# A change to a kernel

A Trainium2 kernel in Tile for eight cores. Each change is traced through the code before it is run; then its result is given, and at the end why.

## The inputs

From the reference program:

~~~python
D_MODEL = 2048
BATCH = 1
SEQ = 256
DEPTH = 1
CHUNK = 64
EPS = 1e-6
GMLP_BLOCK = 128
GMLP_WIDTH = D_MODEL // 2
GMLP_GROUPS = 8
GMLP_GROUP_DIM = GMLP_WIDTH // GMLP_GROUPS
HEAD_DIM = 64
N_Q_HEADS = 16
N_KV_HEADS = 4
GQA_GROUP = N_Q_HEADS // N_KV_HEADS
WINDOW = 128
WINDOW_CHUNKS = WINDOW // CHUNK
Q_WIDTH = N_Q_HEADS * HEAD_DIM
KV_WIDTH = N_KV_HEADS * HEAD_DIM
N_BUCKETS = 32
MAX_DISTANCE = 128
D_FF = 4 * D_MODEL
CONV_WIDTH = 3
OFF_U = 0
OFF_V = OFF_U + GMLP_WIDTH
OFF_Q = OFF_V + GMLP_WIDTH
OFF_K = OFF_Q + Q_WIDTH
OFF_KV = OFF_K + KV_WIDTH
OFF_GA = OFF_KV + KV_WIDTH
OFF_GB = OFF_GA + D_MODEL
IN_COLS = OFF_GB + D_MODEL
kernel_name = "hybrid_gmlp_swa_sink_block"
_drawn_inputs = setup_float32
def setup_float32(seed: int = 0) -> dict:
    key = jax.random.key(0)
    ks = jax.random.split(key, 20)
    f32 = jnp.float32
    nrm = lambda k, shp, sc: jax.random.normal(k, shp, f32) * sc
    return {
        "x": nrm(ks[0], (BATCH, SEQ, D_MODEL), 1.0),
        "ln_pre_mix": 1.0 + nrm(ks[1], (D_MODEL,), 0.05),
        "w_in": nrm(ks[2], (D_MODEL, IN_COLS), D_MODEL ** -0.5),
        "ln_v_g": 1.0 + nrm(ks[3], (GMLP_WIDTH,), 0.05),
        "ln_v_b": nrm(ks[4], (GMLP_WIDTH,), 0.02),
        "w_spatial": nrm(ks[5], (GMLP_GROUPS, GMLP_BLOCK, GMLP_BLOCK), GMLP_BLOCK ** -0.5),
        "b_spatial": 1.0 + nrm(ks[6], (GMLP_GROUPS, GMLP_BLOCK), 0.1),
        "rel_bias": nrm(ks[7], (N_BUCKETS, N_Q_HEADS), 0.2),
        "sinks": nrm(ks[8], (N_Q_HEADS,), 0.5),
        "w_a_out": nrm(ks[9], (GMLP_WIDTH, D_MODEL), GMLP_WIDTH ** -0.5),
        "w_b_out": nrm(ks[10], (Q_WIDTH, D_MODEL), Q_WIDTH ** -0.5),
        "w_o": nrm(ks[11], (D_MODEL, D_MODEL), D_MODEL ** -0.5),
        "ln_post_mix": 1.0 + nrm(ks[12], (D_MODEL,), 0.05),
        "ln_pre_ffn": 1.0 + nrm(ks[13], (D_MODEL,), 0.05),
        "w_up": nrm(ks[14], (D_MODEL, 2 * D_FF), D_MODEL ** -0.5),
        "conv_w": nrm(ks[15], (CONV_WIDTH, 2 * D_FF), CONV_WIDTH ** -0.5),
        "w_down": nrm(ks[16], (D_FF, D_MODEL), D_FF ** -0.5),
        "ln_post_ffn": 1.0 + nrm(ks[17], (D_MODEL,), 0.05),
    }
def setup_float32(seed=0):
    import zlib
    import numpy as np
    out = dict(_drawn_inputs(seed))
    spreads = {}
    factors = {'ln_v_b': 5.617, 'sinks': 8.0}
    for name, (base, spread) in spreads.items():
        noise = np.random.default_rng([zlib.crc32(name.encode()), seed]).standard_normal(out[name].shape)
        drawn = base * np.exp(spread * noise) if base else spread * noise
        out[name] = __import__('jax').numpy.asarray(drawn.astype(out[name].dtype))
    for name, factor in factors.items():
        out[name] = (out[name] * factor).astype(out[name].dtype)
    return out
def setup_inputs():
    return {k: jnp.asarray(v).astype(jnp.bfloat16) for k, v in setup_float32(0).items()}
~~~

## The kernel

This version passes the check below. Lines that stand in the diff are not repeated here, as marked.

~~~python
import contextlib
import numpy as np
import ml_dtypes
import concourse.bass as bass
from concourse import mybir
ALL = ("core_a", "core_b", "hbm")
G = [list(range(8))]
A = mybir.AluOpType
F = mybir.ActivationFunctionType
AX = mybir.AxisListType
BF = mybir.dt.bfloat16
F32 = mybir.dt.float32
EPS = 1e-6
D = 2048
DS = bass.ds
_RUNS = (
    [(15, 37), (14, 27), (13, 18), (12, 14), (11, 9), (10, 7), (9, 4), (8, 4)]
    + [(b, 1) for b in range(7, -1, -1)]
    + [(b, 1) for b in range(17, 24)]
    + [(24, 4), (25, 4), (26, 7), (27, 9), (28, 14), (29, 18)]
)
def input_shard_spec():
    return {
        "w_a_out": (None, ALL),
        "w_b_out": (None, ALL),
        "w_o": (None, ALL),
        "w_down": (None, ALL),
        "ln_v_g": (ALL,),
        "ln_v_b": (ALL,),
        "w_spatial": (ALL, None, None),
        "b_spatial": (ALL, None),
        "rel_bias": (None, ALL),
        "sinks": (ALL,),
        "ln_post_mix": (ALL,),
        "ln_post_ffn": (ALL,),
    }
def _one_hot():
    t = np.zeros((32, 192), np.float32)
    i = 0
    for b, n in _RUNS:
        t[b, i : i + n] = 1.0
        i += n
    assert i == 191
    return t.astype(ml_dtypes.bfloat16)
def kernel(tc, ins, outs):
    nc = tc.nc
    V, S, PE, PO, SP = nc.vector, nc.scalar, nc.tensor, nc.gpsimd, nc.sync
    x = ins["x"][0]
    out = outs[0][0]
    with contextlib.ExitStack() as es:
        cp = es.enter_context(tc.sbuf_pool(name="const", bufs=1))
        wp = es.enter_context(tc.sbuf_pool(name="w", bufs=1))
        rp = es.enter_context(tc.sbuf_pool(name="remote", bufs=1))
        tp = es.enter_context(tc.sbuf_pool(name="tmp", bufs=1))
        pp = es.enter_context(tc.psum_pool(name="ps", bufs=1))
        def pf():
            return pp.tile([128, 512], F32, name="pf", tag="ps", bufs=8)
        def pb():
            return pp.tile([128, 1024], BF, name="pb", tag="ps", bufs=8)
        def after(late, early):
            tc.add_manual_dep(
                late.ins, early.ins.name, mybir.DependencyInfo(mybir.DependencyClass.Sync, mybir.DependencyReason.DATA),
                reason="keeps the exchange ahead in the DMA queues",
            )
        st_ln = rp.tile([128, 8, 4], F32, name="st_ln")
        br_a = rp.tile([128, 8, 256], BF, name="br_a")
        br_b = rp.tile([128, 8, 256], BF, name="br_b")
        mg = [rp.tile([128, 8, 2, 128], BF, name=f"mg{h}") for h in range(2)]
        mp = [rp.tile([128, 8, 2, 128], BF, name=f"mp{h}") for h in range(2)]
        st_m = [rp.tile([128, 8, 3], F32, name=f"st_m{h}") for h in range(2)]
        st_y = [rp.tile([128, 8, 1], F32, name=f"st_y{h}") for h in range(2)]
        act = [rp.tile([128, 8, 256], BF, name=f"act{t}") for t in range(4)]
        remote = [st_ln, br_a, br_b, *mg, *mp, *st_m, *st_y, *act]
        act = act + [br_a, br_b] + [m[:].rearrange("p r j f -> p r (j f)") for m in mg]
        of = [m[:].rearrange("p r j f -> p r (j f)") for m in mp]
        bufs = dict(st_ln=st_ln, br_a=br_a, br_b=br_b)
        for h in range(2):
            bufs.update({f"mg{h}": mg[h], f"mp{h}": mp[h], f"st_m{h}": st_m[h], f"st_y{h}": st_y[h], f"of{h}": of[h]})
        for t in range(8):
            bufs[f"act{t}"] = act[t]
        cc = es.enter_context(
            tc.collective(replica_groups=G, shared_outs=[t[:] for t in remote], sems=len(bufs))
        )
        sem_of = dict(zip(bufs, cc.sems))
        def gather(name, src, pattern="R p f -> S p R f"):
            dst = bufs[name][:]
            inc = cc.remote_dma_broadcast_einops(dst, src, remote_sem=sem_of[name], repeat=pattern)
# ... lines 88 to 99 stand in the diff
            SP.dma_start(out=xn[:, :, c * 512 : (c + 1) * 512], in_=xr[:, :, c * 512 : (c + 1) * 512])
        warm = cp.tile([128, 1], F32, name="warm")
        V.memset(warm[:], 0.0)
        S.activation(out=warm[:], in_=warm[:], func=F.Gelu_apprx_tanh)
        pid = SP.partition_id()
        win = ins["w_in"].rearrange("(k p) c -> p k c", p=128)
        wv = wp.tile([128, 16, 128], BF, name="wv", tag="w4", bufs=4)
# ... lines 107 to 126 stand in the diff
        SP.dma_start(out=wsn[:], in_=ins["w_spatial"][0])
        lgB = cp.tile([128, 128], BF, name="lgB")
        SP.dma_start(out=lgB[:], in_=ins["ln_v_g"][:].partition_broadcast(128))
# ... lines 130 to 176 stand in the diff
        V.memset(ones[:], 1.0)
        onesf = cp.tile([128, 128], F32, name="onesf")
        V.memset(onesf[:], 1.0)
        nhalf = cp.tile([128, 2], F32, name="nhalf")
        V.memset(nhalf[:], -0.5)
        epsc = cp.tile([128, 1], F32, name="epsc")
        V.memset(epsc[:], EPS)
        rev = cp.tile([128, 128], BF, name="rev")
        PO.memset(rev[:], 0.0)
        for base in (-63, -191):
            PO.affine_select(
                out=rev[:], in_=rev[:], compare_op=A.not_equal, fill=1.0, base=base, pattern=[[1, 128]],
                channel_multiplier=1,
            )
        dk = cp.tile([128, 128], BF, name="dk")
        PO.memset(dk[:], 0.0)
        PO.tensor_copy(dk[0:64, 0:64], idn[0:64, 0:64])
        PO.tensor_copy(dk[0:64, 64:128], idn[0:64, 0:64])
        dv = cp.tile([128, 128], BF, name="dv")
        PO.memset(dv[:], 0.0)
        PO.tensor_copy(dv[64:128, 0:64], idn[64:128, 64:128])
# ... lines 198 to 259 stand in the diff
        V.tensor_scalar(out=rs[:], in0=ss[:], scalar1=1.0 / D, scalar2=EPS, op0=A.mult, op1=A.add)
        PO.tensor_tensor(out=rs[:], in0=rs[:], in1=nhalf[:], op=A.pow)
        def proj(o, w, cols=slice(0, 128), ks=range(16)):
            for k in ks:
                PE.matmul(o, w[:, k, cols], xg1[:, k], start=(k == 0), stop=(k == 15))
        ps_g = [[pf(), pf()], [None, None]]
        proj(ps_g[0][0][:, 0:256], wG[0], slice(0, 128))
# ... lines 267 to 273 stand in the diff
            PE.matmul(ps_r[:, h * 128 : h * 128 + 128], onesf[:], diag[:, h], start=True, stop=True)
        V.tensor_copy(rb[:], ps_r[:, 0:256])
        gt = cp.tile([128, 2, 2, 256], BF, name="gt")
        def gate(i, j):
            z = tp.tile([128, 256], F32, name="z", tag="z", bufs=2)
            V.tensor_tensor(out=z[:], in0=ps_g[i][j][:, 0:256], in1=rb[:], op=A.mult)
# ... lines 280 to 292 stand in the diff
            S.activation(
                out=vz[:, h], in_=ps_v[:, h * 128 : h * 128 + 128], func=F.Gelu_apprx_tanh,
                scale=rs[:, h : h + 1], accum_out=lst[:, 2 * h : 2 * h + 1],
            )
            junk = tp.tile([128, 512], BF, name="junk", tag="c0", bufs=2)
            i_lst = V.tensor_tensor_reduce(
                out=junk[:, 0:128], in0=vz[:, h], in1=vz[:, h], scale=1.0, scalar=0.0, op0=A.mult, op1=A.add,
                accum_out=lst[:, 2 * h + 1 : 2 * h + 2],
            )
# ... lines 302 to 318 stand in the diff
        proj(ps_kv[:, 0:256], wkv)
        kvT = cp.tile([128, 256], BF, name="kvT")
        V.tensor_tensor(out=kvT[:], in0=ps_kv[:, 0:256], in1=rb[:], op=A.mult)
        ps_q = pf()
        proj(ps_q[:, 0:256], wq, ks=range(8))
        ps_k = pf()
        PE.matmul(ps_k[:, 0:256], dk[:], kvT[:], start=True, stop=True)
        kk_ = cp.tile([128, 256], BF, name="kk_")
        V.tensor_copy(kk_[:], ps_k[:, 0:256])
        ps_w = pf()
        for i in range(3):
            PE.matmul(ps_w[:, i * 128 : i * 128 + 128], kvT[:, i * 64 : i * 64 + 128], dv[:], start=True, stop=True)
        vv = cp.tile([128, 3, 128], BF, name="vv")
        V.tensor_copy(vv[:].rearrange("p a b -> p (a b)"), ps_w[:, 0:384])
        wsT = cp.tile([128, 128], BF, name="wsT")
        pt = pb()
        PE.transpose(pt[:, 0:128], wsn[:], idn[:])
        V.tensor_copy(wsT[:], pt[:, 0:128])
        V.memset(wsT[64:128, 0:64], 0.0)
        proj(ps_q[:, 0:256], wq, ks=range(8, 16))
        for h in range(2):
            pr = slice(h * 64, h * 64 + 64)
            V.scalar_tensor_tensor(
                out=qbd[pr, :, h, :], in0=ps_q[pr, 0:256].rearrange("p (c q) -> p c q", c=4), scalar=0.125,
                in1=rb[pr, :].rearrange("p (c q) -> p c q", c=4), op0=A.mult, op1=A.mult,
            )
        ps_u = pf()
        proj(ps_u[:, 0:256], wu_, ks=range(8))
        ps_c = pf()
        for c in range(4):
            lo = 64 * (c - 1)
            z = 64 if c == 0 else 0
            o = ps_c[:, c * 128 + z : c * 128 + 128]
# ... lines 352 to 357 stand in the diff
            out=nm[:, 1:4], in_=ps_c[:, 128:512].rearrange("p (c k) -> p c k", c=3), axis=AX.X, op=A.max
        )
        V.tensor_scalar(out=nm[:], in0=nm[:], scalar1=snf[:], scalar2=-1.0, op0=A.max, op1=A.mult)
        pe = cp.tile([128, 4, 128], BF, name="pe")
        den = cp.tile([128, 4], F32, name="den")
        for c in range(4):
            z = 64 if c == 0 else 0
            S.activation(
                out=pe[:, c, z:128], in_=ps_c[:, c * 128 + z : c * 128 + 128], func=F.Exp, bias=nm[:, c : c + 1],
                accum_out=den[:, c : c + 1],
            )
        esk = cp.tile([128, 4], F32, name="esk")
        S.activation(out=esk[:], in_=nm[:], func=F.Exp, bias=snf[:])
        S.activation(out=warm[:], in_=warm[:], func=F.Gelu_apprx_tanh)
        lsum = cp.tile([128, 4], F32, name="lsum")
        V.tensor_reduce(out=lsum[:], in_=st_ln[:].rearrange("p r s -> p s r"), axis=AX.X, op=A.add)
        mom = cp.tile([128, 4], F32, name="mom")
        V.tensor_scalar(out=mom[:], in0=lsum[:], scalar1=1.0 / 1024, scalar2=None, op0=A.mult)
        mom2 = mom[:].rearrange("p (h s) -> p h s", s=2)
        var = cp.tile([128, 2], F32, name="var")
        V.tensor_tensor(out=var[:], in0=mom2[:, :, 0], in1=mom2[:, :, 0], op=A.mult)
        V.tensor_tensor(out=var[:], in0=mom2[:, :, 1], in1=var[:], op=A.subtract)
        V.tensor_scalar(out=var[:], in0=var[:], scalar1=0.0, scalar2=EPS, op0=A.max, op1=A.add)
        PO.tensor_tensor(out=var[:], in0=var[:], in1=nhalf[:], op=A.pow)
        V.tensor_tensor(out=den[:], in0=den[:], in1=esk[:], op=A.add)
        V.reciprocal(den[:], den[:])
        for c in range(4):
            z = 64 if c == 0 else 0
            V.tensor_scalar(out=pe[:, c, z:128], in0=pe[:, c, z:128], scalar1=den[:, c : c + 1], scalar2=None, op0=A.mult)
        ps_g[1] = [pf(), pf()]
        proj(ps_g[1][0][:, 0:256], wG[1], slice(0, 128), range(8))
        pt = pb()
        PE.transpose(pt[0:64, 0:128], pe[:, 0, 64:128], idn[:])
        for c in range(1, 4):
            PE.transpose(pt[:, c * 128 : c * 128 + 128], pe[:, c], idn[:])
        pT = cp.tile([128, 4, 128], BF, name="pT")
        V.tensor_copy(pT[0:64, 0], pt[0:64, 0:128])
        V.tensor_copy(pT[:, 1:4].rearrange("p a b -> p (a b)"), pt[:, 128:512])
        vln = cp.tile([128, 2, 128], BF, name="vln")
        for h in range(2):
            V.tensor_scalar(
                out=vln[:, h], in0=vz[:, h], scalar1=mom[:, 2 * h : 2 * h + 1], scalar2=var[:, h : h + 1],
                op0=A.subtract, op1=A.mult,
            )
        V.tensor_tensor(out=vln[:], in0=vln[:], in1=lgB[:].unsqueeze(1).to_broadcast([128, 2, 128]), op=A.mult)
        V.tensor_tensor(out=vln[:], in0=vln[:], in1=lbB[:].unsqueeze(1).to_broadcast([128, 2, 128]), op=A.add)
        us = tp.tile([128, 256], F32, name="us", tag="z", bufs=2)
        V.tensor_tensor(out=us[:], in0=ps_u[:, 0:256], in1=rb[:], op=A.mult)
        ug = cp.tile([128, 256], BF, name="ug")
        S.activation(out=ug[:], in_=us[:], func=F.Gelu_apprx_tanh)
        ps_o = pf()
        proj(ps_g[1][0][:, 0:256], wG[1], slice(0, 128), range(8, 12))
        PE.matmul(ps_o[:, 0:128], vv[0:64, 0], pT[0:64, 0], start=True, stop=True)
        for c in range(1, 4):
            PE.matmul(ps_o[:, c * 128 : c * 128 + 128], vv[:, c - 1], pT[:, c], start=True, stop=True)
        proj(ps_g[1][0][:, 0:256], wG[1], slice(0, 128), range(12, 16))
        ps_s = pf()
        for h in range(2):
            o = ps_s[:, h * 128 : h * 128 + 128]
            PE.matmul(o, vln[:, h], wsT[:], start=True, stop=False)
            PE.matmul(o, ones[0:1, :], bsp[:], start=False, stop=True)
        at = cp.tile([128, 256], BF, name="at")
        po4 = ps_o[:].rearrange("p (c h q) -> p c h q", c=4, h=2)
        for h in range(2):
            i_at = V.tensor_copy(
                at[h * 64 : h * 64 + 64].rearrange("p (c q) -> p c q", c=4), po4[h * 64 : h * 64 + 64, :, h]
            )
        gather("br_b", at[:])
# ... lines 426 to 457 stand in the diff
                        PE.matmul(
                            ps_y[h][:, i * 256 + j * 128 : i * 256 + j * 128 + 128],
                            wabo[:, i * 8 + r, j * 128 : j * 128 + 128], brs[i][:, r, h * 128 : h * 128 + 128],
                            start=(r == 0), stop=(r == 7),
                        )
        i_mgl = []
        for h in range(2):
# ... lines 465 to 471 stand in the diff
                    in1=ps_y[h][:, i * 256 : i * 256 + 256].rearrange("p (j r) -> p j r", j=2), op0=A.add, op1=A.mult,
                )
# ... lines 474 to 479 stand in the diff
        S.activation(out=warm[:], in_=warm[:], func=F.Sqrt)
        i_mpl, i_stl = [None, None], [None, None]
        def mix_mm(h, j):
            ps = pf()
            for k in range(16):
                PE.matmul(
                    ps[:, 0:128], wabo[:, 16 + k, j * 128 : j * 128 + 128], mg[h][:, k // 2, k % 2],
                    start=(k == 0), stop=(k == 15),
                )
            return ps
        def mix_out(h, j, ps):
            rw = slice(h * 128, h * 128 + 128)
            i_mpl[h] = V.tensor_scalar(
                out=mpl[h][:, j], in0=ps[:, 0:128], scalar1=g1h[:, 2 + j : 3 + j], scalar2=None, op0=A.mult
            )
            S.mul(am[h][:, j], ps[:, 0:128], g1h[:, j : j + 1])
            S.activation(out=sq[h][:, j, 0], in_=ps[:, 0:128], func=F.Square, scale=0.5)
            V.tensor_tensor(out=sq[h][:, j, 1], in0=am[h][:, j], in1=xoT[:, j, rw], op=A.mult)
            V.tensor_tensor(out=sq[h][:, j, 2], in0=am[h][:, j], in1=am[h][:, j], op=A.mult)
        def mix_stat(h):
            ps = pf()
            for s in range(3):
                for j in range(2):
                    PE.matmul(ps[:, s : s + 1], sq[h][:, j, s], ones[:, 0:1], start=(j == 0), stop=(j == 1))
            stl = tp.tile([128, 3], F32, name="stl", tag="stl", bufs=2)
            i_stl[h] = V.tensor_copy(stl[:], ps[:, 0:3])
            gather(f"st_m{h}", stl[:])
        mix_out(0, 0, mix_mm(0, 0))
        mix_out(0, 1, mix_mm(0, 1))
        gather("mp0", mpl[0][:], "R p j f -> S p R j f")
        p0 = mix_mm(1, 0)
        mix_stat(0)
        p1 = mix_mm(1, 1)
        mix_out(1, 0, p0)
# ... lines 514 to 519 stand in the diff
        sm = [cp.tile([128, 8], F32, name=f"sm{h}") for h in range(2)]
        def h_scale(h):
            s_ = sm[h]
            V.tensor_reduce(out=s_[:, 0:3], in_=st_m[h][:].rearrange("p r s -> p s r"), axis=AX.X, op=A.add)
            S.activation(out=s_[:, 3:4], in_=s_[:, 0:1], func=F.Sqrt, scale=1.0 / D, bias=epsc[:])
            V.reciprocal(s_[:, 4:5], s_[:, 3:4])
            dg = tp.tile([128, 128], BF, name="dg", tag="dg", bufs=2)
            V.tensor_scalar(out=dg[:], in0=idn[:], scalar1=s_[:, 4:5], scalar2=None, op0=A.mult)
            ps = pf()
            PE.matmul(ps[:, 0:128], ones[:], dg[:], start=True, stop=True)
            V.tensor_copy(r1b[h][:], ps[:, 0:128])
        def h_make(h, c):
            hv = hh[:, c * 4 : c * 4 + 4, h * 128 : h * 128 + 128]
            V.tensor_tensor(
                out=hv, in0=mp[h][:, 2 * c : 2 * c + 2].rearrange("p r j f -> p (r j) f"),
                in1=r1b[h][:].unsqueeze(1).to_broadcast([128, 4, 128]), op=A.mult,
            )
            V.tensor_tensor(out=hv, in0=hv, in1=xg2[:, c * 4 : c * 4 + 4, h * 128 : h * 128 + 128], op=A.add)
        def h_scale2(h):
            s_ = sm[h]
            V.scalar_tensor_tensor(
                out=s_[:, 5:6], in0=s_[:, 2:3], scalar=s_[:, 4:5], in1=s_[:, 1:2], op0=A.mult, op1=A.add
            )
            V.tensor_tensor(out=s_[:, 5:6], in0=s_[:, 5:6], in1=s_[:, 1:2], op=A.add)
            V.scalar_tensor_tensor(
                out=s_[:, 5:6], in0=s_[:, 5:6], scalar=s_[:, 4:5], in1=ss[:, h : h + 1], op0=A.mult, op1=A.add
            )
            V.tensor_scalar(out=s_[:, 5:6], in0=s_[:, 5:6], scalar1=0.0, scalar2=None, op0=A.max)
            S.activation(out=s_[:, 6:7], in_=s_[:, 5:6], func=F.Sqrt, scale=1.0 / D, bias=epsc[:])
            V.reciprocal(s_[:, 7:8], s_[:, 6:7])
            dg = tp.tile([128, 128], F32, name="dgf", tag="dgf", bufs=2)
            V.tensor_scalar(out=dg[:], in0=idn[:], scalar1=s_[:, 7:8], scalar2=None, op0=A.mult)
            return dg
        def up_mm(ps, t, rows, ks=range(16)):
# ... lines 554 to 560 stand in the diff
        h_scale(0)
        for c in range(4):
            h_make(0, c)
            for t in range(2):
                up_mm(pre[t], t, slice(0, 128), range(c * 4, c * 4 + 4))
        h_scale(1)
        for c in range(4):
            h_make(1, c)
            for t in range(2):
                up_mm(pre[t], t, slice(128, 256), range(c * 4, c * 4 + 4))
        ps = pf()
        for h in range(2):
            dg = h_scale2(h)
            PE.matmul(ps[:, h * 128 : h * 128 + 128], onesf[:], dg[:], start=True, stop=True)
# ... lines 575 to 584 stand in the diff
            rw = slice(h * 128, h * 128 + 128)
            V.tensor_tensor(
                out=am[h][:], in0=am[h][:], in1=r1b[h][:].unsqueeze(1).to_broadcast([128, 2, 128]), op=A.mult
            )
            V.tensor_tensor(out=am[h][:], in0=am[h][:], in1=xoT[:, :, rw], op=A.add)
            pt = pb()
            for j in range(2):
                PE.transpose(pt[:, j * 128 : j * 128 + 128], am[h][:, j], idn[:])
            V.tensor_copy(x2l[h][:], pt[:, 0:256])
        def up_out(t, ps):
            up = tp.tile([128, 2, 258], BF, name="up", tag="up", bufs=2)
            V.memset(up[:, :, 0:2], 0.0)
            for g in range(2):
                V.tensor_tensor(out=up[:, g, 2:258], in0=ps[g], in1=r2[:], op=A.mult)
            c0 = tp.tile([128, 2, 256], BF, name="c0", tag="c0", bufs=2)
            c1 = tp.tile([128, 2, 256], BF, name="c1", tag="c1", bufs=2)
# ... lines 601 to 607 stand in the diff
                        V.tensor_scalar(
                            out=cx[:, g], in0=up[:, g, i : i + 256], scalar1=prm[:, col : col + 1], scalar2=None,
                            op0=A.mult,
                        )
            V.tensor_tensor(out=c1[:], in0=c1[:], in1=c2[:], op=A.add)
            V.tensor_tensor(out=c0[:], in0=c0[:], in1=c1[:], op=A.add)
            S.activation(out=c1[:, 0], in_=c0[:, 0], func=F.Gelu_apprx_tanh)
            al = tp.tile([128, 256], BF, name="al", tag="al", bufs=3)
            V.tensor_tensor(out=al[:], in0=c1[:, 0], in1=c0[:, 1], op=A.mult)
            gather(f"act{t}", al[:])
        for t in range(8):
            if t < 2:
                up_out(t, [pre[t][g][:, 0:256] for g in range(2)])
            else:
                pst = [pf(), pf()]
                up_mm(pst, t, slice(0, 256))
                if t < 4:
                    resid(t - 2)
                up_out(t, [p[:, 0:256] for p in pst])
        S.activation(out=warm[:], in_=warm[:], func=F.Sqrt)
        for h in range(2):
            rw = slice(h * 128, h * 128 + 128)
            ps = pf()
            for t in range(8):
                for r in range(8):
                    PE.matmul(
                        ps[:, 0:256], act[t][:, r, rw], wd[t][:, r], start=(t == 0 and r == 0),
                        stop=(t == 7 and r == 7),
                    )
            junk = tp.tile([128, 512], BF, name="junk", tag="c0", bufs=2)
            sl = tp.tile([128, 1], F32, name="sl", tag="sl", bufs=2)
            S.activation(out=junk[:, 0:256], in_=ps[:, 0:256], func=F.Square, accum_out=sl[:])
            gather(f"st_y{h}", sl[:])
            yl = tp.tile([128, 256], F32, name="yl", tag="z", bufs=2)
            V.tensor_tensor(out=yl[:], in0=ps[:, 0:256], in1=g3B[:], op=A.mult)
            sy = cp.tile([128, 4], F32, name=f"sy{h}")
            V.tensor_reduce(out=sy[:, 0:1], in_=st_y[h][:].rearrange("p r s -> p s r"), axis=AX.X, op=A.add)
            S.activation(out=sy[:, 1:2], in_=sy[:, 0:1], func=F.Sqrt, scale=1.0 / D, bias=epsc[:])
            V.reciprocal(sy[:, 2:3], sy[:, 1:2])
            ol = tp.tile([128, 256], BF, name="ol", tag="al", bufs=3)
            V.scalar_tensor_tensor(
                out=ol[:], in0=yl[:], scalar=sy[:, 2:3], in1=x2l[h][:], op0=A.mult, op1=A.add
            )
            gather(f"of{h}", ol[:])
            for c, e in enumerate((SP, S)):
                e.dma_start(
                    out=out[h * 128 : h * 128 + 128, c * 1024 : c * 1024 + 1024],
                    in_=of[h][:, c * 4 : c * 4 + 4].rearrange("p r f -> p (r f)"),
                )
~~~

## The check

Each version is built for the chip and then run in the instruction-level simulator with its race detector on. The run must end, and the outputs must be finite and agree with the reference within bounds. A version can fail by a data race, a semaphore race, a deadlock, NaN or inf, wrong values, a read of memory that it has not written, or a refusal by the build. The simulator fills memory that was never written with NaN and refuses most reads of bytes that still belong to an earlier tile. Tile gives a tile its slot at its first write; tiles of one tag take their slots in the order in which the code first writes them, while other ready work may be reordered; a deadlock over slots is found when the kernel is built. The race detector takes semaphore waits and drains, with what follows from them, as order. Queue order serves between TensorE's matmuls and transposes, except in the row-tile case below; on another engine it does not order a compute instruction's write after an earlier compute instruction's read, whatever the distance. It also counts as data races, when nothing orders them, two engines on one PSUM bank and 32-partition quadrant, reads included; two matmuls from different row tiles of one tiling mode into one bank and quadrant; and two Pool instructions in which different Q7 cores both read or both write the same 16 partitions, the cores being counted from each operand's start partition. A wait on an engine's compute instruction covers its earlier compute instructions. Most reads of SBUF or PSUM bytes last written under another tensor's name are refused, padding included.

## Change 1, to the kernel above

~~~diff
--- before.py
+++ after.py
@@ -88,12 +88,14 @@
             cc.wait_inc(sem_of[name], inc, acquire=[dst])
         es.enter_context(tc.manual_schedule())
         idn = cp.tile([128, 128], BF, name="idn")
+        ppid = PO.partition_id()
         PO.memset(idn[:], 0.0)
         PO.affine_select(
             out=idn[:], in_=idn[:], compare_op=A.not_equal, fill=1.0, base=0, pattern=[[-1, 128]], channel_multiplier=1
         )
-        stA = cp.tile([16, 128], BF, name="stA")
-        S.dma_start(out=stA[:], in_=ins["ln_pre_mix"].rearrange("(k p) -> k p", p=128))
+        stA = cp.tile([32, 128], BF, name="stA")
+        S.dma_start(out=stA[0:16, :], in_=ins["ln_pre_mix"].rearrange("(k p) -> k p", p=128))
+        S.dma_start(out=stA[16:32, :], in_=ins["ln_pre_ffn"].rearrange("(k p) -> k p", p=128))
         xn = wp.tile([128, 2, D], BF, name="xn", tag="x_out")
         xr = x.rearrange("(h p) c -> p h c", p=128)
         for c in range(4):
@@ -107,20 +109,26 @@
         wkv = wp.tile([128, 16, 128], BF, name="wkv", tag="w4", bufs=4)
         wq = wp.tile([128, 16, 128], BF, name="wq", tag="w4", bufs=4)
         wu_ = wp.tile([128, 16, 128], BF, name="wu_", tag="w4", bufs=4)
-        wG = [wp.tile([128, 16, 256], BF, name=f"wG{i}", tag="w8", bufs=2) for i in range(2)]
+        wG = [wp.tile([128, 16, 256], BF, name=f"wG{i}", tag="w8", bufs=3) for i in range(2)]
         def load(dst, src, n=2):
             k = dst.shape[1] // n
             return [SP.dma_start(out=dst[:, i * k : i * k + k], in_=src[:, i * k : i * k + k]) for i in range(n)]
-        load(wG[0][:], win[:, :, DS(3584 + pid * 256, 256)])
-        stB = cp.tile([72, 128], BF, name="stB")
-        SP.dma_start(out=stB[0:16, :], in_=ins["ln_pre_ffn"].rearrange("(k p) -> k p", p=128))
-        SP.dma_start(out=stB[16:18, :], in_=ins["ln_post_mix"].rearrange("(k p) -> k p", p=128))
-        SP.dma_start(out=stB[18:20, :], in_=ins["ln_pre_ffn"][DS(pid * 256, 256)].rearrange("(k p) -> k p", p=128))
-        load(wv[:], win[:, :, DS(1024 + pid * 128, 128)])
         relb = cp.tile([32, 2], BF, name="relb")
         SP.dma_start(out=relb[:], in_=ins["rel_bias"][:, :])
         oh = cp.tile([32, 192], BF, name="oh")
         SP.dma_start(out=oh[:], in_=nc.inline_tensor(_one_hot(), name="t5_one_hot")[:, :])
+        load(wG[0][:], win[:, :, DS(3584 + pid * 256, 256)])
+        load(wv[:], win[:, :, DS(1024 + pid * 128, 128)])
+        stB = cp.tile([52, 128], BF, name="stB")
+        SP.dma_start(out=stB[0:2, :], in_=ins["ln_post_mix"].rearrange("(k p) -> k p", p=128))
+        SP.dma_start(out=stB[2:4, :], in_=ins["ln_pre_ffn"][DS(pid * 256, 256)].rearrange("(k p) -> k p", p=128))
+        for i in range(6):
+            (SP if i < 2 else PO).dma_start(
+                out=stB[4 + i * 8 : 12 + i * 8, :],
+                in_=ins["conv_w"][i // 2, DS((i % 2) * 8192 + (pid if i < 2 else ppid) * 1024, 1024)].rearrange(
+                    "(k p) -> k p", p=128
+                ),
+            )
         SP.dma_start(out=wkv[:, :, 0:64], in_=win[:, :, DS(3072 + (pid // 2) * 64, 64)])
         SP.dma_start(out=wkv[:, :, 64:128], in_=win[:, :, DS(3328 + (pid // 2) * 64, 64)])
         wsn = cp.tile([128, 128], BF, name="wsn")
@@ -130,47 +138,47 @@
         lbB = cp.tile([128, 128], BF, name="lbB")
         SP.dma_start(out=lbB[:], in_=ins["ln_v_b"][:].partition_broadcast(128))
         bsp = cp.tile([1, 128], BF, name="bsp")
+        snk = cp.tile([128, 1], BF, name="snk")
+        d_q = load(wq[:], win[:, :, DS(2048 + pid * 128, 128)])
         SP.dma_start(out=bsp[:], in_=ins["b_spatial"][:, :])
-        snk = cp.tile([128, 1], BF, name="snk")
         for h in range(2):
             SP.dma_start(out=snk[h * 64 : h * 64 + 64, :], in_=ins["sinks"][h : h + 1].partition_broadcast(64))
-        d_q = load(wq[:], win[:, :, DS(2048 + pid * 128, 128)])
+        load(wu_[:], win[:, :, DS(pid * 128, 128)])
         xo = cp.tile([128, 2, 256], BF, name="xo")
-        load(wu_[:], win[:, :, DS(pid * 128, 128)])
+        SP.dma_start(out=xo[:], in_=xr[:, :, DS(pid * 256, 256)])
         load(wG[1][:], win[:, :, DS(5632 + pid * 256, 256)], 4)
+        g3B = cp.tile([128, 256], BF, name="g3B")
+        SP.dma_start(out=g3B[:], in_=ins["ln_post_ffn"][:].partition_broadcast(128))
         wabo = wp.tile([128, 32, 256], BF, name="wabo", tag="w16", bufs=3)
         d_wa = load(wabo[:, 0:8], ins["w_a_out"].rearrange("(k p) c -> p k c", p=128))
         d_wb = load(wabo[:, 8:16], ins["w_b_out"].rearrange("(k p) c -> p k c", p=128))
-        for i in range(3):
-            for g in range(2):
-                r0 = 20 + i * 16 + g * 8
-                SP.dma_start(
-                    out=stB[r0 : r0 + 8, :],
-                    in_=ins["conv_w"][i, DS(g * 8192 + pid * 1024, 1024)].rearrange("(k p) -> k p", p=128),
-                )
-        SP.dma_start(out=xo[:], in_=xr[:, :, DS(pid * 256, 256)])
-        g3B = cp.tile([128, 256], BF, name="g3B")
-        SP.dma_start(out=g3B[:], in_=ins["ln_post_ffn"][:].partition_broadcast(128))
         d_wo = load(wabo[:, 16:32], ins["w_o"].rearrange("(k p) c -> p k c", p=128), 4)
         wup = ins["w_up"].rearrange("(k p) c -> p k c", p=128)
         wdn = ins["w_down"].rearrange("(r t p) c -> p t r c", p=128, t=8)
-        wu, wd, d_up, d_dn = [None] * 4, [None] * 8, {}, {}
+        wu, wd, d_up = [None] * 4, [None] * 8, {}
         def load_up(s):
-            wu[s] = wp.tile([128, 2, 16, 256], BF, name=f"wu{s}", tag="w16", bufs=3)
+            if s < 3:
+                w = wp.tile([128, 2, 16, 256], BF, name=f"wu{s}", tag="w16", bufs=3)
+                wu[s] = [w[:, 0], w[:, 1]]
+            else:
+                wu[s] = [wp.tile([128, 16, 256], BF, name=f"wu{s}{g}", tag="w8", bufs=3)[:] for g in range(2)]
             d_up[s] = []
             for kk in range(4):
                 for g in range(2):
                     d_up[s].append(SP.dma_start(
-                        out=wu[s][:, g, kk * 4 : kk * 4 + 4],
+                        out=wu[s][g][:, kk * 4 : kk * 4 + 4],
                         in_=wup[:, kk * 4 : kk * 4 + 4, DS(g * 8192 + s * 256 + pid * 1024, 256)],
                     ))
         def load_dn(t):
             if t < 4:
                 wd[t] = wp.tile([128, 8, 256], BF, name=f"wd{t}", tag="w4", bufs=4)[:]
-            elif t % 2 == 0:
-                w = wp.tile([128, 16, 256], BF, name=f"wd{t}", tag="w8", bufs=2)
+            elif t == 4:
+                w = wp.tile([128, 16, 256], BF, name=f"wd{t}", tag="w8", bufs=3)
                 wd[t], wd[t + 1] = w[:, 0:8], w[:, 8:16]
-            d_dn[t] = load(wd[t], wdn[:, t])
+            elif t == 6:
+                w = wp.tile([128, 2, 16, 256], BF, name=f"wd{t}", tag="w16", bufs=3)
+                wd[t], wd[t + 1] = w[:, 0, 0:8], w[:, 0, 8:16]
+            load(wd[t], wdn[:, t])
         load_up(0)
         load_up(1)
         ones = cp.tile([128, 128], BF, name="ones")
@@ -198,62 +206,65 @@
         PO.tensor_copy(dv[64:128, 64:128], idn[64:128, 64:128])
         qbd = cp.tile([128, 4, 2, 64], BF, name="qbd")
         PO.memset(qbd[:], 0.0)
-        xT = wp.tile([128, 16, 256], BF, name="xT")
-        xg1 = wp.tile([128, 16, 256], BF, name="xg1")
-        xg2 = xT
-        g1c = cp.tile([128, 16], F32, name="g1c")
+        xg1 = wp.tile([128, 16, 256], BF, name="xg1", tag="w8", bufs=3)
+        xg2 = wp.tile([128, 16, 256], BF, name="xg2")
+        gc = cp.tile([128, 32], F32, name="gc")
         pt = pb()
-        PE.transpose(pt[:, 0:16], stA[:], idn[0:16, 0:16])
-        V.tensor_copy(g1c[:], pt[:, 0:16])
-        ssp = cp.tile([128, 2, 4], F32, name="ssp")
-        held = {}
+        PE.transpose(pt[:, 0:32], stA[:], idn[0:32, 0:32])
+        V.tensor_copy(gc[:], pt[:, 0:32])
+        ssp = cp.tile([128, 2, 2], F32, name="ssp")
+        held, bank = {}, {}
+        def x_gain(dst, e, kk, g0):
+            src = held[kk // 4, (kk % 4) // 2][:, (kk % 2) * 256 : (kk % 2) * 256 + 256]
+            g = gc[:, g0 + kk : g0 + kk + 1]
+            if e == 0:
+                V.tensor_scalar(out=dst[:, kk], in0=src, scalar1=g, scalar2=None, op0=A.mult)
+            else:
+                S.mul(dst[:, kk], src, g)
         def x_in(c):
             for e in range(2):
-                pt = pb()
+                if c < 3:
+                    pt, lo = pb(), 0
+                    bank[e] = pt
+                else:
+                    pt, lo = bank[e], 512
+                held[c, e] = pt[:, lo : lo + 512]
                 for k in range(2):
                     kk = c * 4 + 2 * e + k
                     for h in range(2):
                         PE.transpose(
-                            pt[:, k * 256 + h * 128 : k * 256 + h * 128 + 128], xn[:, h, kk * 128 : kk * 128 + 128],
-                            idn[:],
+                            held[c, e][:, k * 256 + h * 128 : k * 256 + h * 128 + 128],
+                            xn[:, h, kk * 128 : kk * 128 + 128], idn[:],
                         )
                 for k in range(2):
-                    kk = c * 4 + 2 * e + k
-                    if e == 0:
-                        V.tensor_scalar(
-                            out=xg1[:, kk], in0=pt[:, k * 256 : k * 256 + 256], scalar1=g1c[:, kk : kk + 1],
-                            scalar2=None, op0=A.mult,
-                        )
-                    else:
-                        S.mul(xg1[:, kk], pt[:, k * 256 : k * 256 + 256], g1c[:, kk : kk + 1])
-                held[c, e] = pt
-        def x_keep(c):
-            for e in range(2):
-                kk = c * 4 + 2 * e
-                dst = xT[:, kk : kk + 2].rearrange("p k r -> p (k r)")
-                if e == 0:
-                    V.tensor_copy(dst, held[c, e][:, 0:512])
-                else:
-                    S.copy(dst, held[c, e][:, 0:512])
+                    x_gain(xg1, e, c * 4 + 2 * e + k, 0)
         def x_stat(c):
-            xc = slice(c * 512, c * 512 + 512)
-            junk = tp.tile([128, 512], BF, name="junk", tag="c0", bufs=2)
+            xc = slice(c * 1024, c * 1024 + 1024)
             V.tensor_tensor_reduce(
-                out=junk[:], in0=xn[:, 0, xc], in1=xn[:, 0, xc],
+                out=junk[:, 0], in0=xn[:, 0, xc], in1=xn[:, 0, xc],
                 scale=1.0, scalar=0.0, op0=A.mult, op1=A.add, accum_out=ssp[:, 0, c : c + 1],
             )
-            junk2 = tp.tile([128, 512], BF, name="junk2", tag="c1", bufs=2)
-            S.activation(out=junk2[:], in_=xn[:, 1, xc], func=F.Square, accum_out=ssp[:, 1, c : c + 1])
+            S.activation(out=junk[:, 1], in_=xn[:, 1, xc], func=F.Square, accum_out=ssp[:, 1, c : c + 1])
+        junk = tp.tile([128, 2, 1024], BF, name="junkx", tag="jx")
         x_in(0)
         x_in(1)
-        x_keep(0)
+        for kk in range(4):
+            x_gain(xg2, kk // 2, kk, 16)
         x_in(2)
-        x_keep(1)
         x_in(3)
-        x_keep(2)
-        x_keep(3)
-        for c in range(4):
-            x_stat(c)
+        x_stat(0)
+        x_stat(1)
+        ps_b = pf()
+        PE.matmul(ps_b[0:2, 0:192], relb[:], oh[:], start=True, stop=True)
+        tb_s = cp.tile([2, 192], BF, name="tb_s")
+        V.tensor_copy(tb_s[:], ps_b[0:2, 0:192])
+        tb_d = nc.dram_tensor("t5_table", [2, 192], BF)
+        PO.dma_start(out=tb_d[:, :], in_=tb_s[:])
+        bias = cp.tile([128, 128], BF, name="bias")
+        for h in range(2):
+            src = tb_d[h : h + 1, 0:128]
+            src = bass.AP(src.tensor, src.offset, [[1, 64], [1, 128]])
+            PO.dma_start(out=bias[h * 64 : h * 64 + 64, :], in_=src)
         ss = cp.tile([128, 2], F32, name="ss")
         V.tensor_reduce(out=ss[:], in_=ssp[:], axis=AX.X, op=A.add)
         rs = cp.tile([128, 2], F32, name="rs")
@@ -267,7 +278,16 @@
         diag = tp.tile([128, 2, 128], F32, name="diag", tag="c2", bufs=2)
         for h in range(2):
             V.tensor_scalar(out=diag[:, h], in0=idn[:], scalar1=rs[:, h : h + 1], scalar2=None, op0=A.mult)
+        for kk in range(4, 16):
+            x_gain(xg2, (kk % 4) // 2 if kk < 12 else 0, kk, 16)
         proj(ps_g[0][1][:, 0:256], wG[0], slice(128, 256))
+        ps_v = pf()
+        for h in range(2):
+            for k in range(16):
+                PE.matmul(
+                    ps_v[:, h * 128 : h * 128 + 128], xg1[:, k, h * 128 : h * 128 + 128], wv[:, k],
+                    start=(k == 0), stop=(k == 15),
+                )
         rb = cp.tile([128, 256], F32, name="rb")
         ps_r = pf()
         for h in range(2):
@@ -280,13 +300,6 @@
             S.activation(out=gt[:, i, j], in_=z[:], func=F.Tanh, scale=0.5)
         gate(0, 0)
         gate(0, 1)
-        ps_v = pf()
-        for h in range(2):
-            for k in range(16):
-                PE.matmul(
-                    ps_v[:, h * 128 : h * 128 + 128], xg1[:, k, h * 128 : h * 128 + 128], wv[:, k],
-                    start=(k == 0), stop=(k == 15),
-                )
         vz = cp.tile([128, 2, 128], BF, name="vz")
         lst = cp.tile([128, 4], F32, name="lst")
         for h in range(2):
@@ -302,17 +315,6 @@
         gather("st_ln", lst[:])
         after(d_q[1], i_lst)
         S.activation(out=warm[:], in_=warm[:], func=F.Exp)
-        ps_b = pf()
-        PE.matmul(ps_b[0:2, 0:192], relb[:], oh[:], start=True, stop=True)
-        tb_s = cp.tile([2, 192], BF, name="tb_s")
-        V.tensor_copy(tb_s[:], ps_b[0:2, 0:192])
-        tb_d = nc.dram_tensor("t5_table", [2, 192], BF)
-        S.dma_start(out=tb_d[:, :], in_=tb_s[:])
-        bias = cp.tile([128, 128], BF, name="bias")
-        for h in range(2):
-            src = tb_d[h : h + 1, 0:128]
-            src = bass.AP(src.tensor, src.offset, [[1, 64], [1, 128]])
-            S.dma_start(out=bias[h * 64 : h * 64 + 64, :], in_=src)
         snf = cp.tile([128, 1], F32, name="snf")
         V.tensor_copy(snf[:], snk[:])
         ps_kv = pf()
@@ -352,6 +354,21 @@
             PE.matmul(o, qbd[:, c].rearrange("p a b -> p (a b)"), kk_[:, lo + z : lo + 128], start=True, stop=False)
             PE.matmul(o, rev[:], bias[:, z:128], start=False, stop=True)
         proj(ps_u[:, 0:256], wu_, ks=range(8, 16))
+        prm = cp.tile([128, 52], F32, name="prm")
+        pt = pb()
+        PE.transpose(pt[:, 0:52], stB[:], idn[0:52, 0:52])
+        V.tensor_copy(prm[:], pt[:, 0:52])
+        xoT = cp.tile([128, 2, 256], BF, name="xoT")
+        pt = pb()
+        for j in range(2):
+            for h in range(2):
+                PE.transpose(
+                    pt[:, j * 256 + h * 128 : j * 256 + h * 128 + 128], xo[:, h, j * 128 : j * 128 + 128], idn[:]
+                )
+        V.tensor_copy(xoT[:].rearrange("p j r -> p (j r)"), pt[:, 0:512])
+        g1h = cp.tile([128, 4], F32, name="g1h")
+        V.tensor_scalar(out=g1h[:, 0:2], in0=prm[:, 0:2], scalar1=0.5, scalar2=None, op0=A.mult)
+        V.tensor_tensor(out=g1h[:, 2:4], in0=g1h[:, 0:2], in1=prm[:, 2:4], op=A.mult)
         nm = cp.tile([128, 4], F32, name="nm")
         V.tensor_reduce(out=nm[:, 0:1], in_=ps_c[:, 64:128], axis=AX.X, op=A.max)
         V.tensor_reduce(
@@ -426,32 +443,14 @@
         gm = cp.tile([128, 256], BF, name="gm")
         i_gm = V.tensor_tensor(out=gm[:], in0=ps_s[:, 0:256], in1=ug[:], op=A.mult)
         gather("br_a", gm[:])
-        after(d_wb[0], i_at)
-        after(d_wa[0], i_at)
-        after(d_wo[0], i_gm)
+        after(d_wa[0], i_gm)
+        after(d_wo[0], i_at)
         proj(ps_g[1][1][:, 0:256], wG[1], slice(128, 256))
         gate(1, 0)
         gate(1, 1)
-        prm = cp.tile([128, 68], F32, name="prm")
-        pt = pb()
-        PE.transpose(pt[:, 0:68], stB[0:68, :], idn[0:68, 0:68])
-        V.tensor_copy(prm[:], pt[:, 0:68])
-        xoT = cp.tile([128, 2, 256], BF, name="xoT")
-        pt = pb()
-        for j in range(2):
-            for h in range(2):
-                PE.transpose(
-                    pt[:, j * 256 + h * 128 : j * 256 + h * 128 + 128], xo[:, h, j * 128 : j * 128 + 128], idn[:]
-                )
-        V.tensor_copy(xoT[:].rearrange("p j r -> p (j r)"), pt[:, 0:512])
-        g1h = cp.tile([128, 4], F32, name="g1h")
-        V.tensor_scalar(out=g1h[:, 0:2], in0=prm[:, 16:18], scalar1=0.5, scalar2=None, op0=A.mult)
-        V.tensor_tensor(out=g1h[:, 2:4], in0=g1h[:, 0:2], in1=prm[:, 18:20], op=A.mult)
-        for k in range(16):
-            V.tensor_scalar(out=xg2[:, k], in0=xT[:, k], scalar1=prm[:, k : k + 1], scalar2=None, op0=A.mult)
         brs = (br_a, br_b)
         ps_y = [pf(), pf()]
-        for i in (1, 0):
+        for i in (0, 1):
             for h in range(2):
                 for j in range(2):
                     for r in range(8):
@@ -465,7 +464,7 @@
             rw = slice(h * 128, h * 128 + 128)
             mgl = cp.tile([128, 2, 128], BF, name=f"mgl{h}")
             t2 = []
-            for i in (1, 0):
+            for i in (0, 1):
                 t = tp.tile([128, 2, 128], F32, name="ta", tag=f"ta{i}", bufs=2)
                 V.scalar_tensor_tensor(
                     out=t[:], in0=gt[:, i, :, rw], scalar=1.0,
@@ -474,6 +473,8 @@
                 t2.append(t)
             i_mgl.append(V.tensor_tensor(out=mgl[:], in0=t2[0][:], in1=t2[1][:], op=A.add))
             gather(f"mg{h}", mgl[:], "R p j f -> S p R j f")
+        after(d_wo[2], i_mgl[0])
+        after(d_up[0][0], i_mgl[1])
         am = [cp.tile([128, 2, 128], BF, name=f"am{h}") for h in range(2)]
         mpl = [cp.tile([128, 2, 128], BF, name=f"mpl{h}") for h in range(2)]
         sq = [tp.tile([128, 2, 3, 128], BF, name="sq", tag="sq", bufs=2) for h in range(2)]
@@ -514,6 +515,9 @@
         mix_out(1, 1, p1)
         gather("mp1", mpl[1][:], "R p j f -> S p R j f")
         mix_stat(1)
+        after(d_up[0][4], i_mpl[0])
+        after(d_up[0][6], i_stl[0])
+        after(d_up[1][0], i_stl[1])
         hh = wp.tile([128, 16, 256], BF, name="hh", tag="x_out")
         r2 = cp.tile([128, 256], F32, name="r2")
         r1b = [cp.tile([128, 128], BF, name=f"r1b{h}") for h in range(2)]
@@ -554,7 +558,7 @@
             for k in ks:
                 for g in range(2):
                     PE.matmul(
-                        ps[g][:, rows], wu[t // 2][:, g, k, (t % 2) * 128 : (t % 2) * 128 + 128], hh[:, k, rows],
+                        ps[g][:, rows], wu[t // 2][g][:, k, (t % 2) * 128 : (t % 2) * 128 + 128], hh[:, k, rows],
                         start=(k == 0), stop=(k == 15),
                     )
         pre = [[pf(), pf()] for t in range(2)]
@@ -575,10 +579,8 @@
         V.tensor_copy(r2[:], ps[:, 0:256])
         S.activation(out=warm[:], in_=warm[:], func=F.Gelu_apprx_tanh)
         load_up(2)
-        for t in range(4):
-            load_dn(t)
         load_up(3)
-        for t in range(4, 8):
+        for t in range(8):
             load_dn(t)
         x2l = [cp.tile([128, 256], BF, name=f"x2l{h}") for h in range(2)]
         def resid(h):
@@ -601,7 +603,7 @@
             c2 = tp.tile([128, 2, 256], BF, name="c2", tag="c2", bufs=2)
             for g in range(2):
                 for i, cx in enumerate((c0, c1, c2)):
-                    col = 20 + i * 16 + g * 8 + t
+                    col = 4 + i * 16 + g * 8 + t
                     if i == 0:
                         S.mul(cx[:, g], up[:, g, i : i + 256], prm[:, col : col + 1])
                     else:
~~~

### Trace

1. Hunks in order.
- Setup: `ppid = PO.partition_id()`; `stA` grows to 32 rows with `ln_pre_ffn` in rows 16:32.
- Loads: tag `w8` goes from 2 to 3 bufs; `relb` and `oh` move ahead of `wG[0]`; `stB` becomes 52 rows, four of its six `conv_w` pieces on PO.
- Loads: `d_q` moves ahead of `bsp` and `snk`; `xo` and `g3B` move ahead of `wabo`; `wu[3]` becomes two `w8` tiles; `wd[4..5]` use `w8`, `wd[6..7]` use `w16`.
- x phase: `xg1` joins `w8`; `xg2` is its own tile filled from PSUM; chunk 3 shares banks with chunk 2; a new `jx` junk tile; the bias table moves up and onto PO.
- `ps_v` moves ahead of `ps_r`; `prm`, `xoT`, `g1h` move up before `nm`.
- `after` edges change; the `br` order becomes (0, 1).
- Tail: `wu[t // 2][g]`, load order, and conv column base 4.

2. `stA` and `gc`. Both DMAs together write rows 0:32. `PE.transpose(pt[:, 0:32], stA[:], idn[0:32, 0:32])` reads exactly those rows. Column kk holds `ln_pre_mix` chunk kk and column 16+kk holds `ln_pre_ffn` chunk kk, matching `gc[:, g0 + kk : g0 + kk + 1]` with g0 of 0 and 16. This closes.

3. `stB`. Are all 52 rows written, and in the order read? Rows 0:2 are `ln_post_mix` and 2:4 are the local `ln_pre_ffn`. For i=0 rows 4:12 hold width 0, g 0; i=3 gives rows 28:36 from width 1, g 1; i=5 gives 44:52 from width 2, g 1. The reader uses `col = 4 + i * 16 + g * 8 + t`: i=1, g=1 gives 28. The largest DRAM index is 8192+7168+1024 = 16384, the row length. `g1h` reads 0:2 and 2:4. The PO pieces use PO's own `ppid`, so no register of another engine is read. No other printed line uses the removed columns.

4. PSUM slots. `pb` is 1024 bf16, 2 KiB, one bank. First writes run: `stA` pt in slot 0, x_in(0) in 1 and 2, x_in(1) in 3 and 4, x_in(2) in 5 and 6, x_in(3) none, `ps_b` in 7. `ps_g[0][0]` reuses slot 0 after the `gc` copy. `ps_g[0][1]` and `ps_v` need two more slots; the held tiles of chunk 0 are released by the `x_gain(xg2, kk // 2, kk, 16)` calls for kk 0..3, which stand earlier. `ps_r` can take the slot of `ps_b`, which V's `tb_s` copy releases; that copy and the gains of kk 4 and 5 on V stand ahead of V's `rb` copy. Those gains wait on no later PE work. Thus no slot cycle appears.

5. The shared bank. In x_in(3) `pt, lo = bank[e], 512`, so PE writes columns 512:1024 while V or S may read 0:512. Is that a collision? Both belong to one tile, and Tile serializes two engines on one bank of a tensor. The later gains put kk 10 and 11 on S and kk 14 and 15 on V, both in the e=1 bank. That is a read against a read, which the Trainium skill's PSUM page counts as a collision. The existing `mix_out` has V and S read one `ps` bank and passes the same detector, so read pairs on a tile get ordered as well. V's 14 and 15 follow S's 10 and 11, and S waits on nothing V does after. The transposes overwrite only their aligned words, so chunk 2's data stays for kk 8..11.

6. `x_stat` and `junk`. `junk` is bound to the `jx` tile before the first call, and later rebindings follow both calls. V writes half 0 and S writes half 1; repeats on one engine are write after write with Tile's tracking. `ssp[:, 0, c]` and `ssp[:, 1, c]` for c in 0, 1 cover all four entries that the reduction reads. `x_stat(1)` spans xn columns 1024:2048, all loaded.

7. Bias table on PO. `tb_d` is written from `tb_s`, then read through an AP built on the same tensor, as before but from another queue. The skill's DMA page says one queue does not order such DMAs; the dependency is on the DRAM tensor and Tile produces the semaphore wait. Reads reach offset 63+127 = 190 within 192 columns. Does PO's stall close a cycle? PO waits for V's `tb_s` copy, which needs `ps_b`, `relb` and `oh`; these do not need the `pow` that follows in PO. No cycle.

8. `w8` slots. First writes: `wG0`, `wG1`, `xg1`, `wu30`, `wu31`, `wd4`. The last three wait for the readers of the first three, the latest being `proj(ps_g[1][1]...)`, long before in code. `w16`: `wabo`, `wu0`, `wu1`, `wu2`, `wd6`. `wu2` follows `mix_mm`; `wd6` follows `up_mm` for t 0 and 1, printed before `load_up(2)`. `wd[6]` and `wd[7]` are `w[:, 0, 0:8]` and `w[:, 0, 8:16]`; the unwritten half is never read. All have shape [128, 8, 256], as `wd[t][:, r]` expects. `wu[t // 2][g][:, k, ...]` fits both forms.

9. Space. Pool w: 16 + 24 + 48 + 8 (`x_out`) + 8 (`xg2`) = 104 KiB, unchanged, since `xg1` moved into the third `w8` slot. Tag `jx` adds 4 KiB. Remote is about 40, tmp about 24, const about 23: near 191 KiB of roughly 208. It fits.

10. SP order against the `after` edges. `d_q[1]` waits on `i_lst`. Behind it now stand `bsp`, `snk`, `wu_`, `xo`, `wG[1]`. Does anything up to `i_lst` need them? PE before `ps_v` uses `wG[0]`, `wv`, `relb` and `oh`, all ahead; `snf` is copied after `i_lst`. No cycle.
`d_wa[0]` now waits on `i_gm`. V must first pass the moved `xoT` copy, which needs `xo`; that load now stands ahead of `wabo`. `prm` needs `stB`, ahead on SP or on PO. `wG[1]`, `bsp` and `wq` are ahead too. This closes.

11. Later edges. `d_wo[2]` waits on `i_mgl[0]`, which needs only `wabo[:, 0:16]`, ahead of it and a disjoint region. `d_up[0][0]` waits on `i_mgl[1]`; `d_up[0][4]` on `i_mpl[0]`, which needs all of `d_wo`, ahead; `d_up[0][6]` and `d_up[1][0]` on the `stl` copies, which need no `w_up`. If gathers were issued from SP, the earlier edge `after(d_wo[0], i_gm)` would already have locked against the `st_ln` gather; they are therefore not behind these loads. The lists have 4, 8 and 8 members, so the indices exist.

12. `br` order (0, 1). Each group in `ps_y[h]` starts and stops before the next begins, at columns `i * 256 + j * 128`, so cleared bits harm none. The final add of `t2` is symmetric. All `br` reads still precede the `mg1` gather, so reuse of `br_a` and `br_b` by act4 and act5 keeps its order.

13. Values of `xg2`. Previously xT in bf16 times the gain; now the PSUM transpose times the gain, for kk 0..3 and 4..15, all sixteen written. `h_make` reads it later. The move of `ps_v` alters no operand.

14. Weighing: no fault was found. The riskiest new access is V's read of kk 14 and 15 in the bank where S reads kk 10 and 11; it closes because both go through the single tile `bank[1]`. The second risk, the SP gate on `i_gm`, closes with `SP.dma_start(out=xo[:], ...)` moved ahead of `wabo`. The forecast is a pass.

Verdict before the run: it passes the check (chance of passing: 86 in 100).

### Result

The version deadlocked.

~~~text
concourse.bass_interp.DeadlockException: Deadlock detected!
Core 0, ins I-183, InstDMACopy from kernel.py::115 deadlocked waiting for instruction I-434, InstCustomDveAnt from kernel.py::311 to complete in instruction I-183
Core 0, ins I-184, InstDMACopy from kernel.py::143 deadlocked waiting for instruction I-183, InstDMACopy from kernel.py::115 to start in instruction I-184
Core 0, ins I-185, InstDMACopy from kernel.py::145 deadlocked waiting for instruction I-184, InstDMACopy from kernel.py::143 to start in instruction I-185
Core 0, ins I-186, InstDMACopy from kernel.py::145 deadlocked waiting for instruction I-185, InstDMACopy from kernel.py::145 to start in instruction I-186
Core 0, ins I-187, InstDMACopy from kernel.py::115 deadlocked waiting for instruction I-186, InstDMACopy from kernel.py::145 to start in instruction I-187
Core 0, ins I-187, InstDMACopy from kernel.py::115 deadlocked waiting for instruction I-183, InstDMACopy from kernel.py::115 to start in instruction I-187
Core 0, ins I-188, InstDMACopy from kernel.py::115 deadlocked waiting for instruction I-187, InstDMACopy from kernel.py::115 to start in instruction I-188
Core 0, ins I-190, InstDMACopy from kernel.py::148 deadlocked waiting for instruction I-188, InstDMACopy from kernel.py::115 to start in instruction I-190
Core 0, ins I-191, InstDMACopy from kernel.py::115 deadlocked waiting for instruction I-190, InstDMACopy from kernel.py::148 to start in instruction I-191
Core 0, ins I-192, InstDMACopy from kernel.py::115 deadlocked waiting for instruction I-191, InstDMACopy from kernels/ti
~~~

## Trying a fix

The message has I-183, line 115, wait for I-434, line 311. Line 115 is `load`; I-183 is `d_q[1]`, held by `after(d_q[1], i_lst)`; line 311 is `i_lst`. Line 143 is `bsp`, 145 `snk`, 148 `xo`; the line-115 entries between and after are `wu_` and `wG[1]`. The text is cut before V's side. The change put `xg1` into tag `w8`, whose tiles are first written in code order: `wG[0]`, `wG[1]`, `xg1`. Thus `x_gain(xg1, ...)` likely waits for `wG[1]` to start although a third slot is free. `wG[1]` stands behind `d_q[1]`, which waits for `i_lst`, which needs `ps_v`, which needs `xg1`: a cycle. Step 8 counted slots only. `xg1` needs a tag with no earlier tile behind the gate; moving `wG[1]` behind `wabo` would lock on `i_gm`. `wd4` can reuse `xg1`'s slot. No other printed tag has this slip.

~~~diff
--- before.py
+++ after.py
@@ -110,5 +110,5 @@
         wq = wp.tile([128, 16, 128], BF, name="wq", tag="w4", bufs=4)
         wu_ = wp.tile([128, 16, 128], BF, name="wu_", tag="w4", bufs=4)
-        wG = [wp.tile([128, 16, 256], BF, name=f"wG{i}", tag="w8", bufs=3) for i in range(2)]
+        wG = [wp.tile([128, 16, 256], BF, name=f"wG{i}", tag="w8", bufs=2) for i in range(2)]
         def load(dst, src, n=2):
             k = dst.shape[1] // n
@@ -162,5 +162,5 @@
                 wu[s] = [w[:, 0], w[:, 1]]
             else:
-                wu[s] = [wp.tile([128, 16, 256], BF, name=f"wu{s}{g}", tag="w8", bufs=3)[:] for g in range(2)]
+                wu[s] = [wp.tile([128, 16, 256], BF, name=f"wu{s}{g}", tag="w8", bufs=2)[:] for g in range(2)]
             d_up[s] = []
             for kk in range(4):
@@ -174,5 +174,5 @@
                 wd[t] = wp.tile([128, 8, 256], BF, name=f"wd{t}", tag="w4", bufs=4)[:]
             elif t == 4:
-                w = wp.tile([128, 16, 256], BF, name=f"wd{t}", tag="w8", bufs=3)
+                w = wp.tile([128, 16, 256], BF, name=f"wd{t}", tag="wx", bufs=1)
                 wd[t], wd[t + 1] = w[:, 0:8], w[:, 8:16]
             elif t == 6:
@@ -207,5 +207,5 @@
         qbd = cp.tile([128, 4, 2, 64], BF, name="qbd")
         PO.memset(qbd[:], 0.0)
-        xg1 = wp.tile([128, 16, 256], BF, name="xg1", tag="w8", bufs=3)
+        xg1 = wp.tile([128, 16, 256], BF, name="xg1", tag="wx", bufs=1)
         xg2 = wp.tile([128, 16, 256], BF, name="xg2")
         gc = cp.tile([128, 32], F32, name="gc")
~~~

`xg1` becomes the first tile of `wx`, so its gains wait for no load behind `d_q[1]`. Space stays at three slots of 8 KiB. `wu30` and `wu31` replace `wG[0]` and `wG[1]`, and `wd4` replaces `xg1`; all readers of the old tiles, up to `proj(ps_g[1][1]...)`, precede those loads. The remaining risk is a second fault hidden by the deadlock, in the shared banks or the later `after` edges; their order was recounted without finding one. Chance of passing: 82 in 100.

The patched version passed the check.

The run confirms that splitting the tag ends the deadlock and that no second fault was hidden behind it; the patched version was not run on a chip. The patch cures the fault. It keeps the three slots and the change's reuse of them, and gives up only their interchange: `wd4` is tied to the slot of `xg1`, `wu30` and `wu31` to those of `wG`. No other printed place needs mending.

## Why change 1 failed

The rule that decides is in the check: tiles of one tag are first written in the order in which the code writes them. It holds even where each tile has a slot of its own. Before the change `xg1` had no shared tag, so nothing tied its first write to the load of `wG[1]`, although that load already stood behind the same `after` edge on SP.

On a chip. The build stops while the instructions are being ordered, so no program exists and nothing reaches a chip.

The trace in hindsight. Step 10 went wrong: "PE before `ps_v` uses `wG[0]`, `wv`, `relb` and `oh`, all ahead". It checked only the loads whose data the matmuls read. It left out `xg1`, an operand of both `proj` and `ps_v`, and so the tag order that governs its first write.

Both halves were already written down. Step 8 listed "First writes: `wG0`, `wG1`, `xg1`", and Step 10 itself put `wG[1]` behind `d_q[1]`. Step 8 then asked only which later tiles wait for a released slot, not whether the first three wait for one another.

Step 4's "no slot cycle appears" covers PSUM only, and Step 9's sum for pool `w`, 104 KiB before and after, holds for the patched version too. Step 14's claim that no fault was found falls with Step 10.

To carry over. When a change moves a tile into a shared tag, list that tag's first writes in code order and ask whether any of them waits, through queue order or a dependency, for something that needs a tile later in that list; free slots do not remove that order.
